# A change to a kernel

A Trainium2 kernel in raw Bass. Each change is traced through the code before it is run; then its result is given, and at the end why.

## The inputs

From the reference program:

~~~python
D_MODEL = 1024
BATCH = 1
SEQ = 256
DEPTH = 2
CHUNK = 64
EPS = 1e-6
NEG_INF = -1e30
HEAD_DIM = 64
N_Q_HEADS = 8
N_KV_HEADS = 2
Q_WIDTH = N_Q_HEADS * HEAD_DIM
KV_WIDTH = N_KV_HEADS * HEAD_DIM
WINDOW = 128
WINDOW_CHUNKS = WINDOW // CHUNK
ROPE_THETA = 500000.0
ROT_DIM = HEAD_DIM // 4
LRU_WIDTH = D_MODEL // 2
LRU_BLOCKS = 8
LRU_BLOCK = LRU_WIDTH // LRU_BLOCKS
CONV_WIDTH = 4
LRU_C = 8.0
IN_SPLITS = (Q_WIDTH, Q_WIDTH + KV_WIDTH, Q_WIDTH + 2 * KV_WIDTH, Q_WIDTH + 2 * KV_WIDTH + LRU_WIDTH)
IN_WIDTH = Q_WIDTH + 2 * KV_WIDTH + 2 * LRU_WIDTH
MIX_WIDTH = Q_WIDTH + LRU_WIDTH
SSM_GROUP = 16
SSM_GROUPS = D_MODEL // SSM_GROUP
SSM_STATE = 64
DT_MIN = 0.001
DT_MAX = 0.1
N_GROUPS = 4
EXPERTS_PER_GROUP = 4
N_EXPERTS = N_GROUPS * EXPERTS_PER_GROUP
TOP_K = 2
D_FF_EXPERT = 512
N_AB = (DEPTH + 1) // 2
N_C = DEPTH // 2
kernel_name = "hybrid_swa_rglru_s5_hmoe_block"
~~~

The reference program's inputs, by name, type and shape:

~~~text
x: float32 [1, 256, 1024]
c: float32 [1, 1024]
positions: int32 [1, 256]
ada_w: float32 [2, 1024, 6144]
ada_b: float32 [2, 6144]
norm_mix_g: float32 [2, 1024]
norm_ffn_g: float32 [2, 1024]
ab_w_in: float32 [1, 1024, 1792]
ab_sinks: float32 [1, 8]
ab_conv_w: float32 [1, 4, 512]
ab_conv_b: float32 [1, 512]
ab_gate_a_w: float32 [1, 8, 64, 64]
ab_gate_a_b: float32 [1, 512]
ab_gate_x_w: float32 [1, 8, 64, 64]
ab_gate_x_b: float32 [1, 512]
ab_lambda: float32 [1, 512]
ab_w_out: float32 [1, 1024, 1024]
s5_a_re: float32 [1, 64, 64]
s5_a_im: float32 [1, 64, 64]
s5_log_dt: float32 [1, 64]
s5_b_re: float32 [1, 64, 64, 16]
s5_b_im: float32 [1, 64, 64, 16]
s5_c_re: float32 [1, 64, 16, 64]
s5_c_im: float32 [1, 64, 16, 64]
s5_d: float32 [1, 64, 16]
s5_glu_w: float32 [1, 1024, 2048]
s5_glu_b: float32 [1, 2048]
moe_wg: float32 [2, 1024, 4]
moe_bg: float32 [2, 4]
moe_we: float32 [2, 1024, 4, 4]
moe_be: float32 [2, 4, 4]
moe_w1: float32 [2, 16, 1024, 512]
moe_w3: float32 [2, 16, 1024, 512]
moe_w2: float32 [2, 16, 512, 1024]
final_g: float32 [1024]
~~~

## The kernel

This version passes the check below. Parts that the changes do not touch are left out, as marked.

~~~python
from contextlib import ExitStack
import concourse.bass as bass
from concourse import mybir
F32 = mybir.dt.float32
I32 = mybir.dt.int32
ALU = mybir.AluOpType
ACT = mybir.ActivationFunctionType
AX = mybir.AxisListType
P = 128
D = 1024
T = 256
NB = T // P
KD = D // P
HALF = 512
CHUNK = 64
HEAD = 64
NQ, NKV = 8, 2
# ... lines 18 to 23 left out
NG, EPG = 4, 4
FF = 512
KF = FF // P
# ... lines 27 to 29 left out
STATE, CH = 64, 16
NQT = 32
# ... lines 32 to 34 left out
SLOTS = 6
# ... lines 36 to 38 left out
N_WIN, N_WOUT, N_GLU = 4, 2, 4
PER_GROUP = 3 * EPG
N_MOE = NG * PER_GROUP
MOE_BASE = (N_WIN + N_WOUT, N_WIN + N_WOUT + N_MOE + N_GLU)
GLU_BASE = N_WIN + N_WOUT + N_MOE
ORDER = [("w1", 0), ("w3", 0), ("w1", 1), ("w3", 1), ("w2", 0), ("w1", 2), ("w3", 2), ("w2", 1),
         ("w1", 3), ("w3", 3), ("w2", 2), ("w2", 3)]
# ... lines 46 to 52 stand in the diff
PRIMED = dict.fromkeys(('bu_ready', 'q_used', 'yv_ready', 'q_ready', 'bu_used', 'he_ready', 'y_dve', 'mod1_evac', 'over_yg0', 'over_yg1', 'act_ready', 'heT_ready', 'y_act', 'sil_ready'), 1)
PRIMED.update(q_used=2, q_ready=2)
ROWS = {}
# ... lines 56 to 62 left out
class Chain:
    def __init__(self, eng, sem):
        self.eng, self.sem, self.n, self.off = eng, sem, 0, 0
    def link(self, ins):
        ins.then_inc(self.sem, 1)
        self.n += 1
        self.eng.wait_ge(self.sem, self.off + self.n)
# ... lines 70 to 74 left out
def build(nc, a, out):
    ctx = ExitStack()
    with ctx:
        def sb(name, shape, dt=F32):
            return ctx.enter_context(nc.sbuf_tensor(name, shape, dt))
        sems = {}
        def S(name):
            if name not in sems:
                sems[name] = ctx.enter_context(nc.semaphore(name))
            return sems[name]
        ring = sb("ring", [P, SLOTS, SLOT])
# ... lines 86 to 88 left out
        yg = sb("yg", [P, NG, D])
# ... lines 90 to 92 left out
        before = sb("before", [P, P])
        slot_no = sb("slot_no", [P, P])
# ... lines 95 to 102 left out
        rt = sb("rt", [P, 320])
        rti = sb("rti", [P, 2 + NG], I32)
        slot_hi = sb("slot_hi", [P, P])
        half_of = sb("half_of", [P, 2])
        work = sb("work", [P, WORK])
        PS = ctx.enter_context(nc.psum_tensor("PS", [P, 8, HALF], F32))
        bank = [PS[:, i, :] for i in range(8)]
# ... lines 110 to 138 left out
        assert o <= WORK - 4 * NQT * 16, o
        mixT = yg[:, 0:2, :].rearrange("p a (k t) -> p (a k) t", t=T)
        lr_r = yg[:, 2, :].rearrange("p (k t) -> p k t", t=T)
        lr_i = yg[:, 3, :].rearrange("p (k t) -> p k t", t=T)
# ... lines 143 to 149 left out
        pick = w3(o, NB, NG + 1, P); o += NB * (NG + 1) * P
        sil = w3(o, HALF); o += HALF
        he = w3(o, HALF); o += HALF
# ... lines 153 to 159 stand in the diff
        hg = hT[:, 0:4, :].rearrange("p k t -> p (k t)").rearrange("p (k s) -> p k s", s=P)
        pickT = hT[:, 4:8, :].rearrange("p k t -> p (k t)").rearrange("p (g t) -> p g t", t=T)
        o = T0
        BT = w3(o, 2, KD, P); o += 2 * KD * P
        CT = w3(o, 2, KD, P); o += 2 * KD * P
        s5c = w3(o, 5, NQT); o += 5 * NQT
        E = w3(o, 4, NQT, 16)
        Bl = w3(o, 2, NQT, CH)
        s5i = w3(o + 2 * NQT * CH, 3, P)
        o += 4 * NQT * 16
# ... lines 170 to 172 left out
        bt1 = w3(o, NQT, CH); o += NQT * CH
        bt2 = w3(o, NQT, CH); o += NQT * CH
# ... lines 175 to 193 left out
        def col(name, k):
            at, n = ROWS[name]
# ... lines 196 to 198 left out
        def loaded(eng, n, i=None):
            v = 16 * (n // SLOTS + 1)
            eng.wait_ge(S(f"loaded{n % SLOTS}"), v if i is None else v + i * (16 * PER_GROUP // SLOTS))
        def u3(n, c=HALF):
            return ring[:, n % SLOTS, :].rearrange("p (k c) -> p k c", c=c)
        ada_v = a["ada_w"].rearrange("l (k p) n -> l p k n", p=P)
# ... lines 205 to 209 left out
        def moe_src(L, w, e):
            return moe_v[w][L, :, e, :, :]
        block = ctx.enter_context(nc.Block())
        @block.sync
        def _(sp_):
# ... lines 215 to 217 left out
            signal = {"w1": "a_ps", "w3": "b_ps", "w2": "y_ps"}
            def free_slot(n):
                m = n - SLOTS
                if m < 0:
                    return
                if m in reader:
                    sp_.wait_ge(S(reader[m][0]), reader[m][1])
                else:
                    L = int(m >= MOE_BASE[1])
                    w, e = ORDER[(m - MOE_BASE[L]) % PER_GROUP]
                    sp_.wait_ge(S(signal[w]), 16 * L + EPG * ((m - MOE_BASE[L]) // PER_GROUP) + e + 1)
            def send(n, src, c, width):
                free_slot(n)
                sp_.dma_start(u3(n, c)[:, :, 0:width], src).then_inc(S(f"loaded{n % SLOTS}"), 16)
            def send_expert(L, j, group):
                w, e = ORDER[j]
# ... lines 234 to 255 stand in the diff
                for j in range(SLOTS):
                    free_slot(n0 + j)
                    send_expert(L, j, 0)
                with sp_.Fori(0, NG - 1) as i:
                    for half in range(2):
                        for j in range(SLOTS):
                            w, e = ORDER[j + (0 if half == 0 else SLOTS)]
                            sp_.wait_ge(S(signal[w]), 16 * L + e + 1 + i * EPG)
                            send_expert(L, j + (SLOTS if half == 0 else 0), i + half)
                for j in range(SLOTS, PER_GROUP):
                    free_slot(n0 + (NG - 1) * PER_GROUP + j)
                    send_expert(L, j, NG - 1)
                sp_.wait_ge(S("over_known"), L + 1)
# ... lines 269 to 279 stand in the diff
                        send(GLU_BASE + j, glu[:, :, q * HALF:(q + 1) * HALF], HALF, HALF)
            for b in range(NB):
                sp_.wait_ge(S("out_ready"), b + 1)
                sp_.dma_start(out[0, b * P:(b + 1) * P, :], xhat[:, b, :]).then_inc(S("out_stored"), 16)
            sp_.wait_ge(S("out_stored"), 16 * NB)
        @block.gpsimd
        def _(pool):
# ... lines 287 to 291 left out
            def ada_load(h, j, wait):
                L, r = h
                if wait is not None:
                    pool.wait_ge(S("gemv_done"), wait)
                u, kh = r // 2, r % 2
                pool.dma_start(aring[:, j % ASLOTS, :].rearrange("p (k c) -> p k c", c=HALF),
                               ada_v[L, :, kh * 4:kh * 4 + 4, u * HALF:(u + 1) * HALF]).then_inc(
# ... lines 299 to 311 left out
            g.memset(half_of[64:P, 1:2], 0.0).then_inc(S("consts_ready"), 1)
# ... lines 313 to 349 left out
            with pool.Fori(0, NG) as i:
                for j in range(6):
                    u, kh = j // 2, j % 2
                    pool.wait_ge(S("gemv_done"), A_HALVES + j - ASLOTS + 1 + i * 6)
# ... lines 354 to 382 left out
        def _(act):
            s = nc.scalar
            for name in ('act_ready', 'heT_ready', 'y_act', 'sil_ready'):
                act.sem_inc(S(name), PRIMED[name])
# ... lines 387 to 393 left out
            for name, (at, n) in ROWS.items():
                dst = rows[at:at + n, :]
# ... lines 396 to 401 left out
                act.dma_start(dst, src).then_inc(S("rows_in"), 16)
# ... lines 403 to 407 left out
            for L in range(2):
# ... lines 409 to 412 left out
                act.dma_start(rb[:, L, NG:], a["moe_be"][L:L + 1].rearrange("l g e -> l (g e)").to_broadcast(
                    [P, NG * EPG])).then_inc(S("small_in"), 16)
            s5_rows = a["s5_a_re"][0].rearrange("(q g) p -> q (g p)", g=2)
            s.dma_start(s5i[0:NQT, 0, :], s5_rows).then_inc(S("s5_in"), 16)
            s.dma_start(s5i[0:NQT, 1, :], a["s5_a_im"][0].rearrange("(q g) p -> q (g p)", g=2)).then_inc(S("s5_in"), 16)
            s.dma_start(s5i[0:NQT, 2, 0:2], a["s5_log_dt"][0].rearrange("(q g) -> q g", g=2)).then_inc(S("s5_in"), 16)
# ... lines 419 to 448 left out
            s.activation(rope[:, 4:6, :], rope[:, 2:4, :], ACT.Sin).then_inc(S("rope_ready"), 1)
# ... lines 450 to 466 left out
            s.activation(qT[:, :, :], PS[:, 4:6, :].rearrange("p b (j t) -> p (b j) t", j=2), ACT.Copy).then_inc(
# ... lines 468 to 500 left out
            for j in range(LT):
                last = s.activation(lr_u[:, j, :], lr_r[:, j, :], ACT.Exp, scale=sp[:, 3, j:j + 1])
# ... lines 503 to 507 left out
            for v, name in enumerate(("s5_c_re", "s5_c_im")):
                for u in range(2):
                    s.dma_start(Cn[:, v, :, u * 64:(u + 1) * 64],
                                a[name][0].rearrange("(k g) c p -> (g c) k p", k=KD)).then_inc(S("cn_in"), 16)
# ... lines 512 to 521 stand in the diff
                    s.activation(BT[:, v, hf * 4:hf * 4 + 4, :], bank[4 + hf].rearrange("p (k n) -> p k n", n=P),
                                 ACT.Copy).then_inc(S("bt_evac"), 1)
            for w in range(2):
                for hf in range(2):
                    act.wait_ge(S("ct_ps"), 2 * w + hf + 1)
                    for u in range(2):
                        pr_ = slice(u * 64, u * 64 + 64)
                        dst = CT[pr_, w, hf * 4:hf * 4 + 4, :].rearrange("p k (q g c) -> p (k q) g c", g=2, c=CH)[:, :, u, :]
                        src = bank[6][pr_, :].rearrange("p (k g c) -> p k g c", g=2, c=CH)[:, :, u, :]
                        s.activation(dst, src, ACT.Copy, scale=-1.0 if w else 1.0).then_inc(S("ct_evac"), 1)
            def ffn(L):
                n = 2 * L + 1
# ... lines 534 to 542 stand in the diff
                    for k in range(0, 4):
                        last = s.activation(hg[:, k, :], bank[0][:, k * P:(k + 1) * P], ACT.Identity,
# ... lines 545 to 547 left out
                with act.Fori(0, NG) as i:
# ... lines 549 to 552 left out
                    def he_t(e):
                        act.wait_ge(S("heT_ps"), 16 * L + 4 * i + e + 1)
                        s.activation(heT[:, :], bank[6], ACT.Copy).then_inc(S("heT_ready"), 1)
# ... lines 556 to 564 left out
                    act.wait_ge(S("y_ps"), 16 * L + 4 * i + 4)
                    s.activation(yg[:, bass.ds(i, 1), 0:HALF], bank[4].unsqueeze(1), ACT.Identity, scale=gcur[:, EPG:EPG + 1]).then_inc(
                        S("y_act"), 1)
                gate_row(n)
                act.wait_ge(S("over_known"), L + 1)
# ... lines 570 to 576 stand in the diff
            ffn(0)
            norm(2)
# ... lines 579 to 590 left out
            with act.Fori(0, KD // 2) as kk:
# ... lines 592 to 606 left out
            act.dma_start(fing, a["final_g"].rearrange("(o n) -> o n", o=1).to_broadcast([P, D])).then_inc(S("fg_in"), 16)
            norm(4)
        @block.vector
        def _(dve):
            v = nc.vector
            for name in ('yv_ready', 'q_ready', 'bu_used', 'he_ready', 'y_dve', 'mod1_evac', 'over_yg0', 'over_yg1'):
                dve.sem_inc(S(name), PRIMED[name])
# ... lines 614 to 618 left out
            def fold(r, w, done):
                u, kh = r // 2 % 3, r % 2
                if kh:
                    dve.wait_ge(S("gemv_done"), done)
                for kk in range(4):
                    k = kh * 4 + kk
                    if k == 0:
                        ins = v.tensor_scalar(acc[:, u, :], w[:, kk, :], condc[:, k:k + 1], None, ALU.mult)
                    else:
                        ins = v.scalar_tensor_tensor(acc[:, u, :], w[:, kk, :], condc[:, k:k + 1], acc[:, u, :],
                                                     ALU.mult, ALU.add)
                    if kk < 3:
                        link(ins)
                    else:
                        ins.then_inc(S("gemv_done"), 1)
            def gemv0(lo, hi):
                for r in range(lo, hi):
# ... lines 636 to 644 stand in the diff
            def reduce_angle(src, turns, lo, hi):
                link(v.tensor_scalar(turns, src, 1.0 / (2 * PI), MAGIC, ALU.mult, ALU.add))
# ... lines 647 to 654 left out
            def norm(n):
# ... lines 656 to 660 left out
                v.tensor_scalar(stat[:, 2:4], stat[:, 0:2], 1.0 / D, EPS, ALU.mult, ALU.add).then_inc(S("var_ready"), 1)
# ... lines 662 to 679 left out
            at, n = ROWS["lam"]
# ... lines 681 to 696 left out
            def mod_scale(n, done=True):
                L, sec = n // 2, (SC_M if n % 2 == 0 else SC_F)
                at = ROWS[("mix0", "ffn0", "mix1", "ffn1")[n]][0]
# ... lines 700 to 804 left out
            def residual(n, waits, psum):
# ... lines 806 to 812 left out
                        last = v.tensor_tensor(x[:, b, h * HALF:(h + 1) * HALF], x[:, b, h * HALF:(h + 1) * HALF],
                                               tmp[:, h, :], ALU.add)
# ... lines 815 to 821 stand in the diff
            link(v.tensor_tensor(h2(5), h2(0), dtb, ALU.mult))
# ... lines 823 to 829 stand in the diff
            link(v.tensor_scalar(R[q, 12, :], R[q, 12, :], -1.0, None, ALU.add))
            tt(14, 0, 0, ALU.mult)
            tt(15, 1, 1, ALU.mult)
            tt(14, 14, 15, ALU.add)
            link(v.reciprocal(R[q, 14, :], R[q, 14, :]))
# ... lines 835 to 841 left out
            v.tensor_tensor(R[q, 11, :], R[q, 16, :], R[q, 14, :], ALU.mult).then_inc(S("s5_rows"), 1)
            dve.wait_ge(S("s5_cols_ps"), 1)
            link(v.tensor_copy(s5c[:, :, :], bank[6][:, 0:5 * NQT].rearrange("p (r q) -> p r q", r=5)))
            cb = lambda r: s5c[:, r, :].unsqueeze(2).to_broadcast([P, NQT, CH])
            dve.wait_ge(S("tables_zero"), 2)
            for w, (s1, s2, op) in enumerate(((0, 1, ALU.subtract), (1, 0, ALU.add))):
                link(v.tensor_tensor(bt1[:, :, :], Bl[:, s1, :, :], cb(3), ALU.mult))
                link(v.tensor_tensor(bt2[:, :, :], Bl[:, s2, :, :], cb(4), ALU.mult))
                for u in range(2):
                    pr_ = slice(u * 64, u * 64 + 64)
                    dst = Bp[pr_, w].rearrange("p k (q g c) -> p (k q) g c", g=2, c=CH)[:, :, u, :]
                    v.tensor_tensor(dst, bt1[pr_, :, :], bt2[pr_, :, :], op).then_inc(S("bp_ready"), 1)
# ... lines 854 to 856 left out
            def ffn(L):
# ... lines 858 to 872 left out
                def first_max(val, mx, oh, key):
                    link(v.tensor_reduce(mx, val, AX.X, ALU.max))
                    link(v.tensor_tensor(oh, val, bc(mx), ALU.is_equal))
                    link(v.tensor_tensor(oh, oh, prio, ALU.mult))
                    link(v.tensor_reduce(key, oh, AX.X, ALU.max))
                    link(v.tensor_tensor(oh, oh, bc(key), ALU.is_equal))
                oh = r8(48)
                first_max(lg4, r2(40), oh, r2(42))
                v.tensor_tensor(r8(56), lg4, bc(r2(40)), ALU.subtract).then_inc(S("lg_ready"), 1)
                le = lg[:, :, NG:].rearrange("p b (g e) -> p b g e", g=NG)
                sel = rt[:, 96:128].rearrange("p (b g e) -> p b g e", b=NB, g=NG)
                link(v.tensor_tensor(sel, le, oh.unsqueeze(3).to_broadcast([P, NB, NG, EPG]), ALU.mult))
                les = r8(128)
                link(v.tensor_reduce(les, sel.rearrange("p b g e -> p b e g"), AX.X, ALU.add))
                oh1, oh2 = r8(136), r8(144)
                first_max(les, r2(80), oh1, r2(42))
# ... lines 889 to 897 stand in the diff
                link(v.tensor_tensor(r2(90), r2(88), r2(86), ALU.mult))
# ... lines 899 to 901 left out
                v.tensor_tensor(gt, gt, oh2, ALU.add).then_inc(S("gates_ready"), 1)
# ... lines 903 to 927 stand in the diff
                link(v.tensor_scalar(ov[:, :, 1], rk, float(P), None, ALU.is_equal))
                for g_ in range(NG):
                    last = v.tensor_scalar(r8(200)[:, :, g_], oh[:, :, g_], float(g_), None, ALU.mult)
                link(last)
                link(v.tensor_reduce(r2(208), r8(200), AX.X, ALU.add))
                v.tensor_tensor(ov[:, :, 1], ov[:, :, 1], r2(208), ALU.mult).then_inc(S("ov_ready"), 1)
                dve.wait_ge(S("gsl_ps"), L + 1)
                link(v.tensor_copy(gsl[:, :, 0:EPG], bank[5][:, 16:16 + 20].rearrange("p (g e) -> p g e", e=EPG)))
                v.tensor_copy(rti[:, 0:2], bank[5][:, 40:42]).then_inc(S("over_known"), 1)
                dve.wait_ge(S("over_known"), L + 1)
                def hg_evac(i):
                    dve.wait_ge(S("gathered"), 10 * L + 2 + 2 * i)
                    for k in range(4, KD):
                        last = v.tensor_scalar(hg[:, k, :], bank[2][:, (k - 4) * P:(k - 3) * P],
# ... lines 942 to 944 left out
                n0 = MOE_BASE[L]
                per = 1 + (18 if L == 0 else 0)
                with dve.Fori(0, NG) as i:
# ... lines 948 to 952 left out
                    for e in range(EPG):
                        dve.wait_ge(S("sil_ready"), 1 + 16 * L + 4 * i + e + 1)
                        dve.wait_ge(S("b_ps"), 16 * L + 4 * i + e + 1)
                        if e or L:
                            dve.wait_ge(S("heT_ps"), 16 * L + 4 * i + e)
# ... lines 958 to 966 left out
                    dve.wait_ge(S("y_ps"), 16 * L + 4 * i + 4)
# ... lines 968 to 982 left out
                v.tensor_copy(pickT[:, :, :], PS[:, 0:2, :].rearrange("p c (g t) -> p (c g) t", t=T)).then_inc(
# ... lines 984 to 995 left out
                n_over = dve.value_load(rti[0:1, 0:1], min_val=0, max_val=T)
                with dve.If(n_over > 0):
                    oc = Chain(dve, S(f"over_order{L}"))
                    oc.link(v.memset(yg[:, 0, :], 0.0))
                    with dve.Fori(0, EPG) as e:
                        oc.enter(e, 1)
                        dve.wait_ge(S(f"over_sil{L}"), e + 1)
# ... lines 1003 to 1016 stand in the diff
                                                    ALU.mult))
# ... lines 1018 to 1026 left out
            with dve.Fori(0, KD // 2) as kk:
                ch.enter(kk, per)
                for m, j in ((0, 0), (0, 1), (1, 0), (1, 1)):
                    n = 4 * kk + 2 * m + j
                    bre = PS[:, 2 * j:2 * j + 2, 0:T]
                    bim = PS[:, 2 * j:2 * j + 2, T:2 * T]
# ... lines 1033 to 1076 left out
        def _(pe):
            mm = nc.tensor.matmul
            for name in ('bu_ready', 'q_used'):
                pe.sem_inc(S(name), PRIMED[name])
            def tr(dst, src, n=P):
                return nc.tensor.transpose(dst, src, ident[0:n, 0:n])
# ... lines 1083 to 1086 left out
            tr(bank[2][:, 0:KD], crow, KD).then_inc(S("c_ps"), 1)
# ... lines 1088 to 1090 left out
            tr(bank[1][:, 6 * KD:12 * KD], brow[:, 1, :], 6 * KD).then_inc(S("cols_ps"), 1)
# ... lines 1092 to 1098 left out
            def mod0(lo, hi):
                if lo:
                    pe.wait_ge(S("mod_cols"), 1)
                for u in range(lo, hi):
                    pe.wait_ge(S("gemv_done"), 2 * u + 2)
# ... lines 1104 to 1140 left out
            for j in range(LT):
                at = 768 + j * P
# ... lines 1143 to 1149 left out
            for j in range(LT):
                at = 1280 + j * P
# ... lines 1152 to 1175 left out
            for b in range(NB):
                n_k = P * (b + 1)
                for i in range(4):
                    for r in range(2):
                        h = 2 * i + r
                        if b == 0:
                            dst = PS[:, r, i * P:(i + 1) * P]
                        else:
                            dst = PS[:, (4, 2)[r] + i // 2, (i % 2) * T:(i % 2 + 1) * T]
# ... lines 1185 to 1200 left out
            def weigh(f):
                b, part = pieces[f]
                pe.wait_ge(S("pT_ready"), f + 1)
                for m, (hh, kb) in enumerate(part):
                    r, i = hh // 4, hh % 4
                    h = 2 * i + r
                    at = (NQ + NKV) * HEAD + (h // 4) * HEAD
# ... lines 1208 to 1230 left out
            for b in range(NB):
                for h in range(2):
# ... lines 1233 to 1241 left out
                    if (b, h) == (0, 1):
                        pe.wait_ge(S("bp_ready"), 4)
                        for v_ in range(2):
                            for hf in range(2):
                                if v_:
                                    pe.wait_ge(S("bt_evac"), 1 + hf)
                                for kk in range(4):
                                    last = tr(bank[4 + hf][:, kk * P:(kk + 1) * P], Bp[:, v_, hf * 4 + kk, :])
                                last.then_inc(S("bt_ps"), 1)
            pe.wait_ge(S("cn_in"), 64)
            for v_ in range(2):
                for hf in range(2):
                    if v_ or hf:
                        pe.wait_ge(S("ct_evac"), 2 * (2 * v_ + hf))
                    for kk in range(4):
                        last = tr(bank[6][:, kk * P:(kk + 1) * P], Cn[:, v_, hf * 4 + kk, :])
                    last.then_inc(S("ct_ps"), 1)
# ... lines 1259 to 1264 stand in the diff
                turn_x(n)
                hT_ready(n)
                if L == 0:
                    pe.wait_ge(S("small_in"), 16 * 9)
                for b in range(NB):
                    for k in range(KD):
                        last = mm(bank[4][:, b * 20:b * 20 + 20], hT[:, k, b * P:(b + 1) * P], wr_sb[:, L, k, :],
# ... lines 1272 to 1274 left out
                oh = rt[:, 48:56].rearrange("p (b g) -> p b g", b=NB)
                mm(bank[5][:, 0:4], before[:, :], oh[:, 0, :], start=True, stop=True)
                mm(bank[5][:, 4:8], before[:, :], oh[:, 1, :], start=True, stop=False)
                mm(bank[5][:, 4:8], ones[:, :], oh[:, 0, :], start=False, stop=True)
                for b in range(NB):
                    last = mm(bank[5][:, 8:12], ones[:, :], oh[:, b, :], start=b == 0, stop=b == NB - 1)
# ... lines 1281 to 1292 left out
                def gather(i):
                    for k in range(KD):
                        for b in range(NB):
                            last = mm(bank[2 * (k // 4)][:, (k % 4) * P:(k % 4 + 1) * P],
                                      xhat[:, b, k * P:(k + 1) * P], pick[:, b, i, :], start=b == 0, stop=b == NB - 1)
# ... lines 1298 to 1300 left out
                with pe.Fori(0, NG) as i:
                    e0 = 16 * L + 4 * i
                    def up(e, narrow):
# ... lines 1304 to 1306 left out
                        for w, sem, last_reader, bk in (("w1", "a_ps", "sil_ready", 0), ("w3", "b_ps", "he_ready", 2)):
                            j = AT[(w, e)]
# ... lines 1309 to 1350 stand in the diff
                            up(0, narrow)
                            up(1, narrow)
                            down(0, narrow)
                            up(2, narrow)
                            down(1, narrow)
                            up(3, narrow)
                            down(2, narrow)
# ... lines 1358 to 1360 left out
                            down(3, narrow)
                    if L == 0:
                        pe.wait_ge(S("gemv_done"), A_HALVES + 6 + 6 * i)
                        pe.wait_ge(S("mod_cols"), 2)
# ... lines 1365 to 1370 stand in the diff
                pe.wait_ge(S("hg_dve"), 5 * L + 5)
                for g in range(NG):
                    for b in range(NB):
                        last = tr(bank[g // 2][:, (g % 2) * T + b * P:(g % 2) * T + (b + 1) * P], pick[:, b, g, :])
# ... lines 1375 to 1379 left out
                for b in range(NB):
                    for h in range(2):
                        for g in range(NG):
# ... lines 1383 to 1422 stand in the diff
            gate_row(2)
            pe.wait_ge(S("grow_ready"), 3)
            hT_ready(2)
            def bu(k, m, j):
                if j == 0:
                    pe.wait_ge(S("cur_ready"), k + 1)
                for q4 in (2 * j, 2 * j + 1):
                    pp = slice(32 * q4, 32 * q4 + 32)
                    for w in range(2):
                        last = mm(PS[:, q4, w * T:(w + 1) * T], bcur[pp, m, w, :], ucur[pp, m, :], start=True, stop=True)
# ... lines 1433 to 1435 left out
            with pe.Fori(0, KD // 2) as kk:
# ... lines 1437 to 1451 left out
            for h in range(2):
                for part in range(2):
# ... lines 1454 to 1456 left out
                    for b in range(NB):
                        dst = bank[4 * h + 2 * part + b]
# ... lines 1459 to 1479 left out
~~~

## The check

Each version is built for the chip and then run in the instruction-level simulator with its race detector on. The run must end, and the outputs must be finite and agree with the reference within bounds. A version can fail by a data race, a semaphore race, a deadlock, NaN or inf, wrong values, a read of memory that it has not written, or a refusal by the build. The simulator fills memory that was never written with NaN and refuses most reads of bytes that still belong to an earlier tile.

## Change 1, to the kernel above

~~~diff
--- before.py
+++ after.py
@@ -46,7 +46,7 @@
 AT = {key: n for n, key in enumerate(ORDER)}
 A_HALVES = 24
 A_UNITS = 12
-RING_ADA = (0, 1, 4, 5)
+RING_ADA = {0: (4, 0), 1: (5, 0), 2: (3, 0), 4: (4, 1), 5: (5, 1)}
 A_HALF0 = [2 * u + kh for u in range(A_UNITS) if u not in RING_ADA for kh in range(2)]
 GEMV_OF = (2, 1, 2, 1)
 SH_M, SC_M, G_M, SH_F, SC_F, G_F = range(6)
@@ -153,7 +153,7 @@
         heT = w3(o, HALF); o += HALF
         gsl = w3(o, NG + 1, EPG + 2); o += (NG + 1) * (EPG + 2)
         gcur = w3(o, EPG + 2); o += EPG + 2
-        slotv = heT.rearrange("p (g s) -> p g s", g=NG)
+        slotv = [heT[:, g * P:(g + 1) * P] for g in range(NG)] + [he[:, 0:P]]
         Et = w3(o, 2, NQT * 8); o += 2 * NQT * 8
         Ew = w3(o, 5, NQT); o += 5 * NQT
         assert o <= T0, o
@@ -234,22 +234,22 @@
                 sp_.dma_start(u3(MOE_BASE[L] + j, D if w == "w2" else FF), moe_src(L, w, group * EPG + e)).then_inc(
                     S(f"loaded{(MOE_BASE[L] + j) % SLOTS}"), 16)
             def send_ada(u):
-                sp_.dma_start(u3(N_WIN + u % 2), ada_v[0, :, :, u * HALF:(u + 1) * HALF]).then_inc(
-                    S(f"ada_ring{u % 2}"), 16)
+                slot = RING_ADA[u][0]
+                sp_.dma_start(u3(slot), ada_v[0, :, :, u * HALF:(u + 1) * HALF]).then_inc(S(f"ada_ring{slot}"), 16)
             win = a["ab_w_in"][0].rearrange("(k p) n -> p k n", p=P)
-            for u in RING_ADA[0:2]:
+            for u in (0, 1, 2):
                 send_ada(u)
             for j in range(N_WIN):
                 w = min(HALF, IN_W - j * HALF)
+                if j == 3:
+                    sp_.wait_ge(S("gemv_done"), 2)
+                    send_ada(4)
+                    sp_.wait_ge(S("gemv_done"), 6)
                 send(j, win[:, :, j * HALF:j * HALF + w], HALF, w)
-                if j == 1:
-                    sp_.wait_ge(S("gemv_done"), 5)
-                elif j > 1:
-                    sp_.wait_ge(S("gemv_done"), 2 * j)
-                    send_ada(RING_ADA[j])
+            send_ada(5)
             wout = a["ab_w_out"][0].rearrange("(k p) n -> p k n", p=P)
             for j in range(N_WOUT):
-                sp_.wait_ge(S("gemv_done"), 2 * RING_ADA[2 + j] + 2)
+                sp_.wait_ge(S("gemv_done"), 2 * (4 + j) + 2)
                 send(N_WIN + j, wout[:, :, j * HALF:(j + 1) * HALF], HALF, HALF)
             for L in range(2):
                 n0 = MOE_BASE[L]
@@ -269,11 +269,13 @@
                 n_over = sp_.value_load(rti[0:1, 0:1], min_val=0, max_val=T)
                 grp = sp_.value_load(rti[0:1, 1:2], min_val=0, max_val=MAXG)
                 with sp_.If(n_over > 0):
-                    with sp_.Fori(0, EPG) as e:
-                        for j, w in enumerate(("w1", "w3", "w2")):
-                            sp_.wait_ge(S(f"over_used{L}"), e * 3 + (j + 1))
+                    with sp_.Fori(0, EPG // 2) as ee:
+                        for j in range(SLOTS):
+                            w = ("w1", "w3", "w2")[j % 3]
+                            sp_.wait_ge(S(f"over_used{L}"), ee * SLOTS + (j + 1))
                             cw = D if w == "w2" else FF
-                            sp_.dma_start(u3(j, cw), moe_src(L, w, grp * EPG + e)).then_inc(S(f"over_in{L}_{j}"), 16)
+                            sp_.dma_start(u3(j, cw), moe_src(L, w, grp * EPG + ee * 2 + j // 3)).then_inc(
+                                S(f"over_in{L}_{j}"), 16)
                 if L == 0:
                     glu = a["s5_glu_w"][0].rearrange("(k p) n -> p k n", p=P)
                     for j, q in enumerate((0, 2, 1, 3)):
@@ -512,10 +514,10 @@
             act.wait_ge(S("s5_in"), 16 * 5)
             act.wait_ge(S("pv_done"), 6)
             R = s5r
-            s.activation(R[0:NQT, 4, 0:2], s5i[0:NQT, 2, 0:2], ACT.Exp).then_inc(S("dt_ready"), 1)
+            s.activation(R[0:NQT, 4, 0:2], s5i[0:NQT, 2, 0:2], ACT.Exp).then_inc(S("s5_act"), 1)
             act.wait_ge(S("s5_th"), 1)
             s.activation(R[0:NQT, 7, :], R[0:NQT, 5, :], ACT.Exp)
-            s.activation(R[0:NQT, 8:10, :], R[0:NQT, 10:12, :], ACT.Sin).then_inc(S("s5_trig"), 1)
+            s.activation(R[0:NQT, 8:10, :], R[0:NQT, 10:12, :], ACT.Sin).then_inc(S("s5_act"), 1)
             for v in range(2):
                 for hf in range(2):
                     act.wait_ge(S("bt_ps"), 2 * v + hf + 1)
@@ -534,9 +536,9 @@
                 norm(n)
                 modulate(n)
                 act.wait_ge(S("lg_ready"), L + 1)
-                s.activation(rt[:, 64:64 + 8], rt[:, 56:56 + 8], ACT.Exp).then_inc(S("eg_ready"), 1)
+                s.activation(rt[:, 64:64 + 8], rt[:, 56:56 + 8], ACT.Exp).then_inc(S("exp_ready"), 1)
                 act.wait_ge(S("l2_ready"), L + 1)
-                s.activation(rt[:, 86:88], rt[:, 84:86], ACT.Exp).then_inc(S("e2_ready"), 1)
+                s.activation(rt[:, 86:88], rt[:, 84:86], ACT.Exp).then_inc(S("exp_ready"), 1)
                 n0 = MOE_BASE[L]
                 def hg_evac(i):
                     act.wait_ge(S("gathered"), 10 * L + 1 + 2 * i)
@@ -570,7 +572,7 @@
                 n_over = act.value_load(rti[0:1, 0:1], min_val=0, max_val=T)
                 with act.If(n_over > 0):
                     with act.Fori(0, EPG) as e:
-                        act.wait_ge(S(f"over_used{L}"), e * 3 + 5)
+                        act.wait_ge(S(f"over_used{L}"), e * 3 + SLOTS + 2)
                         s.activation(sil[:, :], bank[0], ACT.Silu).then_inc(S(f"over_sil{L}"), 1)
                         act.wait_ge(S(f"over_heT{L}"), e + 1)
                         s.activation(heT[:, :], bank[6], ACT.Copy).then_inc(S(f"over_hT{L}"), 1)
@@ -636,9 +638,9 @@
                     if r % 2 == 0 and r // 2 >= 3:
                         dve.wait_ge(S("mod_ps"), r // 2 - 2)
                     if r // 2 in RING_ADA:
-                        at = RING_ADA.index(r // 2)
-                        dve.wait_ge(S(f"ada_ring{at % 2}"), 16 * (at // 2 + 1))
-                        fold(r, u3(N_WIN + at % 2)[:, 4 * (r % 2):4 * (r % 2) + 4, :], r)
+                        slot, turn = RING_ADA[r // 2]
+                        dve.wait_ge(S(f"ada_ring{slot}"), 16 * (turn + 1))
+                        fold(r, u3(slot)[:, 4 * (r % 2):4 * (r % 2) + 4, :], r)
                     else:
                         j = A_HALF0.index(r)
                         gemv(r, j, 16 * (j // ASLOTS + 1), r)
@@ -815,7 +817,7 @@
                 return last
             R = s5r
             q = slice(0, NQT)
-            dve.wait_ge(S("dt_ready"), 1)
+            dve.wait_ge(S("s5_act"), 1)
             dtb = R[q, 4, 0:2].unsqueeze(2).to_broadcast([NQT, 2, STATE])
             h2 = lambda r: R[q, r, :].rearrange("q (g p) -> q g p", g=2)
             link(v.tensor_copy(R[q, 0:2, :], s5i[q, 0:2, :]))
@@ -823,7 +825,7 @@
             link(v.tensor_tensor(h2(6), h2(1), dtb, ALU.mult))
             reduce_angle(R[q, 6, :], R[q, 12, :], R[q, 10, :], R[q, 11, :])
             v.tensor_scalar(R[q, 10, :], R[q, 10, :], -1.0, PI / 2, ALU.mult, ALU.add).then_inc(S("s5_th"), 1)
-            dve.wait_ge(S("s5_trig"), 1)
+            dve.wait_ge(S("s5_act"), 2)
             tt = lambda d, s1, s2, op: link(v.tensor_tensor(R[q, d, :], R[q, s1, :], R[q, s2, :], op))
             tt(12, 7, 8, ALU.mult)
             tt(13, 7, 9, ALU.mult)
@@ -889,9 +891,9 @@
                 link(v.scalar_tensor_tensor(rt[:, 152:160], rt[:, 136:144], -1e30, rt[:, 128:136], ALU.mult, ALU.add))
                 first_max(r8(152), r2(82), oh2, r2(42))
                 v.tensor_tensor(r2(84), r2(82), r2(80), ALU.subtract).then_inc(S("l2_ready"), 1)
-                dve.wait_ge(S("eg_ready"), L + 1)
+                dve.wait_ge(S("exp_ready"), 2 * L + 1)
                 link(v.tensor_reduce(r2(88), r8(64), AX.X, ALU.add))
-                dve.wait_ge(S("e2_ready"), L + 1)
+                dve.wait_ge(S("exp_ready"), 2 * L + 2)
                 link(v.tensor_scalar(r2(90), r2(86), 1.0, None, ALU.add))
                 link(v.tensor_tensor(r2(88), r2(88), r2(90), ALU.mult))
                 link(v.reciprocal(r2(88), r2(88)))
@@ -903,25 +905,27 @@
                 dve.wait_ge(S("gates_ready"), L + 1)
                 dve.wait_ge(S("rank_ps"), L + 1)
                 rk = r2(168)
-                nar = rt[:, 212:216]
-                link(v.tensor_scalar(nar, bank[5][:, 8:12], 64.5, None, ALU.is_lt))
-                v.tensor_copy(rti[:, 2:2 + NG], nar)
+                nar = rt[:, 212:217]
+                v.tensor_scalar(nar[:, 0:NG], bank[5][:, 8:12], 64.5, None, ALU.is_lt)
+                link(v.tensor_reduce(rt[:, 218:219], bank[5][:, 8:12], AX.X, ALU.max))
+                link(v.tensor_scalar(nar[:, NG:], rt[:, 218:219], P + 64.5, None, ALU.is_lt))
+                v.tensor_copy(rti[:, 2:2 + NG], nar[:, 0:NG])
                 for w in range(2):
-                    v.tensor_scalar(gsl[:, 0:NG, EPG + w], nar, half_of[:, w:w + 1], 1.0, ALU.mult, ALU.add)
-                link(v.tensor_scalar(rt[:, 216:220], nar, -1.0, None, ALU.mult))
-                for g_ in range(NG):
-                    last = v.scalar_tensor_tensor(slotv[:, g_, :], slot_hi[:, :], rt[:, 216 + g_:217 + g_],
-                                                  slot_no[:, :], ALU.mult, ALU.add)
+                    v.tensor_scalar(gsl[:, :, EPG + w], nar, half_of[:, w:w + 1], 1.0, ALU.mult, ALU.add)
+                link(v.tensor_scalar(rt[:, 220:225], nar, -1.0, None, ALU.mult))
+                for g_ in range(NG + 1):
+                    last = v.scalar_tensor_tensor(slotv[g_], slot_hi[:, :], rt[:, 220 + g_:221 + g_], slot_no[:, :],
+                                                  ALU.mult, ALU.add)
                 link(last)
                 link(v.tensor_tensor(r8(176), oh, bank[5][:, 0:8].rearrange("p (b g) -> p b g", b=NB), ALU.mult))
                 link(v.tensor_reduce(rk, r8(176), AX.X, ALU.add))
                 for b in range(NB):
                     for g_ in range(NG):
-                        v.tensor_scalar(pick[:, b, g_, :], slotv[:, g_, :], rt[:, 168 + b:169 + b], oh[:, b, g_:g_ + 1],
+                        v.tensor_scalar(pick[:, b, g_, :], slotv[g_], rt[:, 168 + b:169 + b], oh[:, b, g_:g_ + 1],
                                         ALU.is_equal, ALU.mult)
                 link(v.tensor_scalar(r2(170), rk, -float(P), None, ALU.add))
                 for b in range(NB):
-                    last = v.tensor_scalar(pick[:, b, NG, :], slot_no[:, :], rt[:, 170 + b:171 + b], None, ALU.is_equal)
+                    last = v.tensor_scalar(pick[:, b, NG, :], slotv[NG], rt[:, 170 + b:171 + b], None, ALU.is_equal)
                 last.then_inc(S("pick_ready"), 1)
                 ov = rt[:, 192:196].rearrange("p (b n) -> p b n", b=NB)
                 link(v.tensor_scalar(ov[:, :, 0], rk, float(P), None, ALU.is_ge))
@@ -1003,14 +1007,17 @@
                         oc.link(v.tensor_copy(gcur[:, 0:1], gsl[:, NG, bass.ds(e, 1)]))
                         v.scalar_tensor_tensor(he[:, :], sil[:, :], gcur[:, 0:1], bank[2], ALU.mult,
                                                ALU.mult).then_inc(S(f"over_he{L}"), 1)
-                        dve.wait_ge(S(f"over_used{L}"), e * 3 + 6)
-                        v.tensor_tensor(yg[:, 0, :], yg[:, 0, :], PS[:, 4:6, :].rearrange("p b n -> p (b n)"),
-                                        ALU.add).then_inc(S(f"over_yg{L}"), 1)
+                        dve.wait_ge(S(f"over_used{L}"), e * 3 + SLOTS + 3)
+                        for h in range(2):
+                            last = v.scalar_tensor_tensor(yg[:, 0, h * HALF:(h + 1) * HALF], bank[4 + h],
+                                                          gsl[:, NG, EPG + h:EPG + h + 1],
+                                                          yg[:, 0, h * HALF:(h + 1) * HALF], ALU.mult, ALU.add)
+                        last.then_inc(S(f"over_yg{L}"), 1)
                         dve.wait_ge(S(f"over_yg{L}"), 1 + e + 1)
                     oc.leave(EPG)
-                    dve.wait_ge(S(f"over_pT{L}"), 1)
-                    v.tensor_copy(pickT[:, 0, :], bank[6][:, 0:T]).then_inc(S(f"over_pick{L}"), 1)
-                    dve.wait_ge(S(f"over_sc{L}"), 1)
+                    dve.wait_ge(S(f"over_heT{L}"), EPG + 1)
+                    v.tensor_copy(pickT[:, 0, :], bank[6][:, 0:T]).then_inc(S(f"over_he{L}"), 1)
+                    dve.wait_ge(S(f"over_heT{L}"), EPG + 2)
                     for b in range(NB):
                         for h in range(2):
                             oc.link(v.tensor_tensor(tmp[:, h, :], bank[2 * b + h], grow[:, h * HALF:(h + 1) * HALF],
@@ -1259,6 +1266,29 @@
             pe.wait_ge(S("bt_evac"), 4)
             pe.wait_ge(S("ct_evac"), 8)
             pe.wait_ge(S("x_new"), 1)
+            def product_up(dst, w, narrow):
+                for k in range(KD):
+                    if narrow:
+                        for u in range(2):
+                            last = mm(dst[64 * u:64 * u + 64, 0:256], hg[:, k, 0:64], w[:, k, 256 * u:256 * u + 256],
+                                      start=k == 0, stop=k == KD - 1)
+                    else:
+                        last = mm(dst, hg[:, k, :], w[:, k, :], start=k == 0, stop=k == KD - 1)
+                return last
+            def turn_he(narrow):
+                for c4 in range(2 if narrow else 4):
+                    last = tr(bank[6][:, c4 * P:(c4 + 1) * P], he[:, c4 * P:(c4 + 1) * P])
+                return last
+            def product_down(w, narrow, start, stop):
+                steps = [(h, c4) for h in range(2) for c4 in range(KF)]
+                if narrow:
+                    steps = [(h, c4) for c4 in range(KF) for h in range(2)]
+                for h, c4 in steps:
+                    at = (c4 % 2) * P + (c4 // 2) * 64 if narrow else c4 * P
+                    dst = bank[4 + h][64 * h:64 * h + 64, :] if narrow else bank[4 + h]
+                    last = mm(dst, heT[:, at:at + (64 if narrow else P)], w[:, c4, h * HALF:(h + 1) * HALF],
+                              start=start and c4 == 0, stop=stop and c4 == KF - 1)
+                return last
             def ffn(L):
                 n = 2 * L + 1
                 n0 = MOE_BASE[L]
@@ -1309,42 +1339,18 @@
                             loaded(pe, n0 + j, i)
                             if e >= 1 or L == 1:
                                 pe.wait_ge(S(last_reader), e0 + e - 1 + PRIMED.get(last_reader, 0))
-                            for k in range(KD):
-                                if narrow:
-                                    for u in range(2):
-                                        last = mm(bank[bk + e % 2][64 * u:64 * u + 64, 0:256], hg[:, k, 0:64],
-                                                  u3(n0 + j)[:, k, 256 * u:256 * u + 256], start=k == 0,
-                                                  stop=k == KD - 1)
-                                else:
-                                    last = mm(bank[bk + e % 2], hg[:, k, :], u3(n0 + j)[:, k, :], start=k == 0,
-                                              stop=k == KD - 1)
-                            last.then_inc(S(sem), 1)
+                            product_up(bank[bk + e % 2], u3(n0 + j), narrow).then_inc(S(sem), 1)
                     def down(e, narrow):
                         pe.wait_ge(S("he_ready"), 1 + e0 + e + 1)
                         pe.wait_ge(S("heT_ready"), 1 + e0 + e)
-                        for c4 in range(2 if narrow else 4):
-                            last = tr(bank[6][:, c4 * P:(c4 + 1) * P], he[:, c4 * P:(c4 + 1) * P])
-                        last.then_inc(S("heT_ps"), 1)
+                        turn_he(narrow).then_inc(S("heT_ps"), 1)
                         j = AT[("w2", e)]
                         loaded(pe, n0 + j, i)
                         pe.wait_ge(S("heT_ready"), 1 + e0 + e + 1)
                         if e == 0:
                             pe.wait_ge(S("y_act"), 1 + NG * L + i)
                             pe.wait_ge(S("y_dve"), 1 + NG * L + i)
-                        if narrow:
-                            for c4 in range(KF):
-                                at = (c4 % 2) * P + (c4 // 2) * 64
-                                for h in range(2):
-                                    last = mm(bank[4 + h][64 * h:64 * h + 64, :], heT[:, at:at + 64],
-                                              u3(n0 + j, D)[:, c4, h * HALF:(h + 1) * HALF],
-                                              start=e == 0 and c4 == 0, stop=e == EPG - 1 and c4 == KF - 1)
-                        else:
-                            for h in range(2):
-                                for c4 in range(KF):
-                                    last = mm(bank[4 + h], heT[:, c4 * P:(c4 + 1) * P],
-                                              u3(n0 + j, D)[:, c4, h * HALF:(h + 1) * HALF],
-                                              start=e == 0 and c4 == 0, stop=e == EPG - 1 and c4 == KF - 1)
-                        last.then_inc(S("y_ps"), 1)
+                        product_down(u3(n0 + j, D), narrow, e == 0, e == EPG - 1).then_inc(S("y_ps"), 1)
                     is_narrow = pe.value_load(rti[0:1, bass.ds(i + 2, 1)], min_val=0, max_val=1)
                     for narrow, branch in ((True, is_narrow > 0), (False, is_narrow < 1)):
                         with pe.If(branch):
@@ -1365,6 +1371,10 @@
                         pe.wait_ge(S("mod1_evac"), 1 + i)
                         for u in range(3):
                             mod_cols(u, 64 + 4 * u)
+                pe.wait_ge(S("over_known"), L + 1)
+                n_over = pe.value_load(rti[0:1, 0:1], min_val=0, max_val=T)
+                for _ in range(SLOTS):
+                    pe.sem_inc(S(f"over_used{L}"), 1)
                 pe.wait_ge(S("he_ready"), 1 + 16 * L + 16)
                 pe.wait_ge(S("sil_ready"), 1 + 16 * L + 16)
                 pe.wait_ge(S("hg_act"), 5 * L + 5)
@@ -1383,40 +1393,34 @@
                             last = mm(bank[2 * b + h], pickT[:, g, b * P:(b + 1) * P],
                                       yg[:, g, h * HALF:(h + 1) * HALF], start=g == 0, stop=g == NG - 1)
                         last.then_inc(S("sc_ps"), 1)
-                pe.wait_ge(S("over_known"), L + 1)
-                n_over = pe.value_load(rti[0:1, 0:1], min_val=0, max_val=T)
                 with pe.If(n_over > 0):
                     pe.wait_ge(S("x_main"), L + 1)
-                    for _ in range(3):
-                        pe.sem_inc(S(f"over_used{L}"), 1)
-                    with pe.Fori(0, EPG) as e:
-                        for j in range(2):
-                            pe.wait_ge(S(f"over_in{L}_{j}"), 16 * (e + 1))
-                            for k in range(KD):
-                                last = mm(bank[2 * j], hg[:, k, :], u3(j)[:, k, :], start=k == 0, stop=k == KD - 1)
-                            last.then_inc(S(f"over_used{L}"), 1)
-                        pe.wait_ge(S(f"over_he{L}"), e + 1)
-                        for c4 in range(4):
-                            last = tr(bank[6][:, c4 * P:(c4 + 1) * P], he[:, c4 * P:(c4 + 1) * P])
-                        last.then_inc(S(f"over_heT{L}"), 1)
-                        pe.wait_ge(S(f"over_hT{L}"), e + 1)
-                        pe.wait_ge(S(f"over_yg{L}"), 1 + e)
-                        pe.wait_ge(S(f"over_in{L}_2"), 16 * (e + 1))
-                        for h in range(2):
-                            for c4 in range(KF):
-                                last = mm(bank[4 + h], heT[:, c4 * P:(c4 + 1) * P],
-                                          u3(2, D)[:, c4, h * HALF:(h + 1) * HALF], start=c4 == 0, stop=c4 == KF - 1)
-                        last.then_inc(S(f"over_used{L}"), 1)
+                    for narrow, branch in ((True, n_over < 65), (False, n_over > 64)):
+                        with pe.If(branch):
+                            with pe.Fori(0, EPG // 2) as ee:
+                                for u in range(2):
+                                    e = ee * 2 + u
+                                    for j in range(2):
+                                        pe.wait_ge(S(f"over_in{L}_{3 * u + j}"), 16 * (ee + 1))
+                                        product_up(bank[2 * j], u3(3 * u + j), narrow).then_inc(
+                                            S(f"over_used{L}"), 1)
+                                    pe.wait_ge(S(f"over_he{L}"), e + 1)
+                                    turn_he(narrow).then_inc(S(f"over_heT{L}"), 1)
+                                    pe.wait_ge(S(f"over_hT{L}"), e + 1)
+                                    pe.wait_ge(S(f"over_yg{L}"), 1 + e)
+                                    pe.wait_ge(S(f"over_in{L}_{3 * u + 2}"), 16 * (ee + 1))
+                                    product_down(u3(3 * u + 2, D), narrow, True, True).then_inc(
+                                        S(f"over_used{L}"), 1)
                     pe.wait_ge(S(f"over_yg{L}"), 1 + EPG)
                     for b in range(NB):
                         last = tr(bank[6][:, b * P:(b + 1) * P], pick[:, b, NG, :])
-                    last.then_inc(S(f"over_pT{L}"), 1)
-                    pe.wait_ge(S(f"over_pick{L}"), 1)
+                    last.then_inc(S(f"over_heT{L}"), 1)
+                    pe.wait_ge(S(f"over_he{L}"), EPG + 1)
                     for b in range(NB):
                         for h in range(2):
                             last = mm(bank[2 * b + h], pickT[:, 0, b * P:(b + 1) * P],
                                       yg[:, 0, h * HALF:(h + 1) * HALF], start=True, stop=True)
-                    last.then_inc(S(f"over_sc{L}"), 1)
+                    last.then_inc(S(f"over_heT{L}"), 1)
                 pe.wait_ge(S("x_new"), 2 * L + 2)
             ffn(0)
             turn_x(2)
~~~

### Trace

1. Hunks in order.
- RING_ADA becomes a map unit -> (slot, turn), with unit 2 added in slot 3. A_HALF0 shrinks to 14 halves.
- slotv becomes five views, the fifth being he[:, 0:128].
- Sync sends units 0, 1, 2, 4, 5 into slots 4, 5, 3, 4, 5.
- The overflow loads go from slots 0..2 over four trips to slots 0..5 over two trips.
- dt_ready/s5_trig merge into s5_act, and eg_ready/e2_ready into exp_ready.
- ACT and DVE thresholds on over_used rise by 3.
- The DVE fold takes slot and turn from the map.
- nar grows to five columns, with rt 218 and 220:225.
- The overflow add is masked by gsl[:, NG, EPG+h].
- over_pT, over_pick and over_sc merge into over_heT and over_he.
- PE gets helper functions. Its six over_used primes move to directly after the main Fori, outside the If and before all the waits there.
- The overflow products get a narrow branch.

2. Ada loads. Slot 4: unit 0 brings ada_ring4 to 16, and unit 4 goes out after gemv_done 2, which the last fold of half 1 gives. The wait for unit 4 is 32. Slot 3: unit 2 brings ada_ring3 to 16, and win3 follows gemv_done 6, so its reads are over. Slot 5: unit 5 follows the same wait, and unit 1 finished at 4. wout in slots 4 and 5 waits 10 and 12, the ends of units 4 and 5. These overwrites are ordered.

3. Can win3 deadlock on gemv_done 6? Units 0..2 need ada_ring4, 5 and 3, all sent before any win. The mod_ps wait starts only at unit 3. No cycle appears. The aring slot and count for layer 1 use ASLOTS and perhaps len(A_HALF0) in lines left out, so nothing rests on them.

4. Merged exp_ready. In L=0 ACT gives 1 and then 2, in L=1 3 and 4. DVE waits 1, 2 and then 3, 4, and ACT is the only incrementer. s5_act reaches 1 after the Exp and 2 after the Sin, which waits for s5_th. The intervening Exp of row 7 is before the Sin on a strict FIFO. Closed.

5. Slot tables. The max count goes to rt 218, and the test is < 192.5, so n_over <= 64 gives 1. PE's narrow branch is n_over < 65, the same boundary. RAW: the reduce is linked, the compare is linked, and the first nar write is older on the same queue. he[:, 0:128] is written by DVE. The layer 0 readers on PE (turn_he) finished before y_ps 16, which DVE waited for, and in an overflow before over_heT 5. PSUM reads by tensor_reduce are legal on VectorE. Whether rt 224 has another owner is in lines left out.

6. Narrow overflow arithmetic. Up writes dst[64u:64u+64, 0:256], and turn_he transposes two blocks. Down reads heT at (c4%2)*128 + (c4//2)*64, giving 0, 128, 64, 192, into bank[4+h][64h:64h+64]. The other 64 partitions are old data, multiplied by gsl[:, NG, EPG+h] in the same masking scheme as the main groups. Each bank is full-height finite data from the preceding work. Both copies of a slot then sum in the scatter.

7. over_used counts. The primes give 6. Trip ee=0: up gives 7 and 8, down 9, then 10, 11, 12. Sync at ee=1 waits 7..12, each the use of its own slot. ACT waits 3e+8: e=0 at 8, e=3 at 17. DVE waits 3e+9: 9 and 18. The final PE value is 18. over_in reaches 16 and then 32 per slot. over_heT is 4, then 5 and 6; over_he is 4, then 5. No cycle.

8. What do the six primes promise? The old code had `pe.wait_ge(S("x_main"), L + 1)` in front of three primes. The new `pe.sem_inc(S(f"over_used{L}"), 1)` follows only the Fori and `over_known`, which DVE gave before the experts ran. The last group ends with down(3), whose product_down reads the w2 slot. MOE_BASE[1] is 58, so position 11 lies in slot 69 % 6 = 3; for L=0 it is slot 17 % 6 = 5.

9. Does sync wait for that read elsewhere? Its last free_slot calls cover the previous occupants, positions 0..5 of group 3. The y_ps 16(L+1) count, given by down(3), is not waited for before the overflow loads. Position 10 is safe: its matmuls precede the turn of he(3), whose heT_ready was waited for. Positions 8 and 9 are safe through he_ready. Only position 11 is open.

10. Does PE's own order close it? The sem_inc is bare and attached to no matmul. The Trainium skill, on PSUM's engine and sequencer instructions, states that a sequencer-only increment waits for earlier instructions to be dispatched, not completed. So over_used can reach 6 while the down(3) matmuls still read slot 3 (L=1). Sync then passes `ee * SLOTS + (j + 1)` = 4 and starts the DMA into slot 3. In L=0 the gemv and mod waits follow down(3), but L=1 has none of them. The y_ps, sc_ps and x_main ordering comes too late for the DMA.

11. After the overflow in L=0, sync sends GLU loads into slots 0..3. Its printed If gives no final over_used wait, and the map `reader` is left out, so this stays open.

12. Weighing. The counts and arithmetic close. The certain lack of order is the overflow DMA into the slot of the last w2. It matters only where n_over > 0, which the inputs decide and the print does not show. It also needs the detector to treat a bare increment as not covering matmuls in flight. If the branch is taken, a data race on the ring is expected first. Otherwise the version should pass.

Verdict before the run: it fails with a data race (chance of passing: 45 in 100).

### Result

The version failed with a data race.

~~~text
RaceCondition: Single-core race (core 0)
WRITE(ring) without proper synchronization with prior op READ(ring) which is PE instruction #2128, but this WRITE is only synchronized with PE instructions through #2127. The current op is SDMA packets on HWDGE queue of SP (qSPDynamicHW) engines 0,1,2,3,4,5,6,7,8,9,10,11,12,13,14,15 (#114 on engine 0).
Prior Instruction I-4594 :  PE Matmult wait:S[heT_ready]>=R[PE_tmp_4586] out=[dt.float32@PS_set+2048:[[4096, 64], [1, 512]]] in=[dt.float32@ring_set+12288:[[24576, 128], [1, 512]], dt.float32@work_set+7936:[[15712, 128], [1, 64]]] start_tensor_calc=False stop_tensor_calc=False tile_size=(128, 64) tile_position=(0, 0) 
Current Instruction I-422 :  SP DMACopy out=[dt.float32@ring_set+12288:[[24576, 128], [512, 8], [1, 512]], R64[SP_bcreg0_lo:SP_bcreg0_hi]] in=[dt.float32@in_moe_w1_set:R[SP_tmp_420][[512, 128], [65536, 8], [1, 512]], R64[SP_bcreg0_lo:SP_bcreg0_hi]] queue=qSPDynamicHW mode=Copy oob_is_err=True cce_op=AluOpType.bypass single_packet=False ant_dge_precooked=True  update:S[over_in1_3]+=16
~~~

## Trying a fix

Steps 8 to 10 found it. The WRITE is over_in1_3, the w1 load into slot 3 (ring_set+12288). PE #2128 is down(3)'s narrow matmul into bank 4, left uncovered by the bare primes. They must follow its completion, which y_ps 16 * L + 16 reports; waiting there keeps the early prefetch.

~~~diff
--- before.py
+++ after.py
@@ -1374,4 +1374,5 @@
                 pe.wait_ge(S("over_known"), L + 1)
                 n_over = pe.value_load(rti[0:1, 0:1], min_val=0, max_val=T)
+                pe.wait_ge(S("y_ps"), 16 * L + 16)
                 for _ in range(SLOTS):
                     pe.sem_inc(S(f"over_used{L}"), 1)
~~~

Each layer raises y_ps sixteen times, so the wait is met by the last matmul of down(3), already issued; no deadlock follows. All six primes then come after every expert read of the ring. The narrow overflow, masked addition and merged counts have yet to run to the end. What the GLU loads into slots 0 to 3 wait for depends on the left-out map reader; they are likely ordered as before. These leave a moderate risk. Chance of passing: 82 in 100.

The patched version passed the check.

The run confirms that no race is reported on the ring in the simulator on these inputs; the patched version was not run on a chip. The patch cures the fault: the primes now follow an increment that the last matmul of `down(3)` carries. It gives up the overlap of that product with the release of the slots; the release before `x_main` and the other hunks stay. The forecast's remark on the map `reader` is a guess at left-out lines.

## Why change 1 failed

The deciding rule is from the Trainium skill's PSUM page: a sequencer increment waits for earlier instructions to be dispatched, not completed. The kernel before the change waited for `x_main` in front of its primes; that count likely comes from DVE after the scatter matmuls, in lines left out. By the skill's TensorE page matmuls complete in program order, so one wait on the last of them covers all the reads. A chip could be harmed too (not run): the load may overwrite weights still being streamed.

The trace in hindsight. The forecast was right. Steps 8 to 10 decided it and hold. Step 1 is loose where it puts the primes before all the waits after the Fori: the `over_known` wait stands in front of them, as step 8 says. The message settles both doubts of step 12: the overflow branch is taken, since I-422 is an overflow load, and the detector does not credit the bare increment with matmuls in flight. It names only layer 1, so the gemv and mod cover suggested for L=0 in step 10 stays unproved. Steps 3, 5 and 11 left points open on left-out lines; the patched version's pass shows no fault there under the simulator on these inputs. Step 11's GLU loads stand unchanged in the patched version; the pass tests them against overflow reads only if layer 0 takes its overflow branch, which the message, naming layer 1, does not show.

To carry over. When a bare semaphore increment that frees a buffer is moved ahead of a wait, find the last engine instruction that reads the buffer and check that a completion increment attached to it, or to a later compute instruction of its engine (on PE a later matmul), is waited for before the bare increment, or that an explicit drain of that engine stands between, or otherwise that the wait comes before the write that reuses the buffer.
